# Final layer norm of the prompt: weighting half of the channels early and subtracting the mean on the tensor engine, with the sample tail rearranged to match

A Trainium2 kernel in raw Bass, reviewed for correctness before it was run.

## The reference

~~~python
import math
import jax, jax.numpy as jnp
from jax import lax
import numpy as np
D_MODEL = 1024
BATCH = 1
SEQ = 256
DEPTH = 2
DEC_BATCH = 8
DEC_SEQ = 1
PAST_LEN = 2048
PAGE_SIZE = 128
POOL_WIDTH = D_MODEL // 2
LRU_WIDTH = D_MODEL - POOL_WIDTH
MIX_WIDTH = POOL_WIDTH + LRU_WIDTH
IN_WIDTH = POOL_WIDTH + 2 * LRU_WIDTH
POOL_WINDOWS = (2, 4, 8, 16)
N_POOL_GROUPS = len(POOL_WINDOWS)
POOL_GROUP_DIM = POOL_WIDTH // N_POOL_GROUPS
POOL_BUF = max(POOL_WINDOWS) - 1
N_LRU_HEADS = 8
LRU_HEAD_DIM = LRU_WIDTH // N_LRU_HEADS
CONV_WIDTH = 4
LRU_C = 8.0
D_FF = 128 * int(round(8 * D_MODEL / 3 / 128))
N_MOD = 9
ALPHA = (2 * DEPTH) ** 0.25
BETA = (8 * DEPTH) ** -0.25
LN_EPS = 1e-5
kernel_name = "hybrid_pool_rglru_macaron_deepnorm_step"
def layer_norm(x, g, b):
    xf = x.astype(jnp.float32)
    mu = jnp.mean(xf, -1, keepdims=True)
    var = jnp.mean(jnp.square(xf - mu), -1, keepdims=True)
    y = (xf - mu) * lax.rsqrt(var + LN_EPS)
    return (y * g.astype(jnp.float32) + b.astype(jnp.float32)).astype(x.dtype)
def modulate(x, shift, scale):
    return x * (1.0 + scale[:, None, :]) + shift[:, None, :]
def swiglu(h, w_gu, w_down):
    gu = jnp.einsum('bld,df->blf', h, w_gu)
    g, u = jnp.split(gu, 2, axis=-1)
    return jnp.einsum('blf,fd->bld', jax.nn.silu(g) * u, w_down)
def pool_mixer(u, buf, pos0, w_pool, pool_scale):
    B, L, _ = u.shape
    z = jnp.concatenate([buf.astype(u.dtype), u], axis=1)
    cs = jnp.cumsum(z.astype(jnp.float32), axis=1)
    cs = jnp.pad(cs, ((0, 0), (1, 0), (0, 0)))
    end = cs[:, POOL_BUF + 1:]
    pos = pos0 + jnp.arange(L)
    means = []
    for g, w in enumerate(POOL_WINDOWS):
        sl = slice(g * POOL_GROUP_DIM, (g + 1) * POOL_GROUP_DIM)
        start = cs[:, POOL_BUF + 1 - w: POOL_BUF + 1 - w + L, sl]
        cnt = jnp.minimum(pos + 1, w).astype(jnp.float32)[None, :, None]
        means.append((end[..., sl] - start) / cnt)
    pooled = jnp.concatenate(means, axis=-1).astype(u.dtype) - u
    pooled = pooled.reshape(B, L, N_POOL_GROUPS, POOL_GROUP_DIM)
    y = jnp.einsum('blgc,gcd->blgd', pooled, w_pool).reshape(B, L, POOL_WIDTH)
    return y * pool_scale, z[:, -POOL_BUF:]
def causal_conv(v, buf, conv_w, conv_b):
    L = v.shape[1]
    z = jnp.concatenate([buf.astype(v.dtype), v], axis=1)
    y = conv_b + sum(z[:, k:k + L] * conv_w[k] for k in range(CONV_WIDTH))
    return y, z[:, -(CONV_WIDTH - 1):]
def rglru(xc, h0, w_a, b_a, w_x, b_x, lam):
    B, L, _ = xc.shape
    xh = xc.reshape(B, L, N_LRU_HEADS, LRU_HEAD_DIM)
    r = jax.nn.sigmoid(jnp.einsum('blhi,hij->blhj', xh, w_a).reshape(B, L, LRU_WIDTH) + b_a)
    i = jax.nn.sigmoid(jnp.einsum('blhi,hij->blhj', xh, w_x).reshape(B, L, LRU_WIDTH) + b_x)
    log_a = -LRU_C * r.astype(jnp.float32) * jax.nn.softplus(-lam.astype(jnp.float32))
    a = jnp.exp(log_a)
    mult = jnp.sqrt(-jnp.expm1(2.0 * log_a))
    bx = mult * (i * xc).astype(jnp.float32)
    def step(h, inp):
        a_t, b_t = inp
        h = a_t * h + b_t
        return h, h
    hT, hs = lax.scan(step, h0.astype(jnp.float32), (jnp.swapaxes(a, 0, 1), jnp.swapaxes(bx, 0, 1)))
    return jnp.swapaxes(hs, 0, 1).astype(xc.dtype), hT.astype(h0.dtype)
def layer(x, c, st_pool, st_conv, st_h, pos0,
          w_ada, b_ada, ffn1_wgu, ffn1_wdown, w_in, w_out, w_pool, pool_scale,
          conv_w, conv_b, w_rg_a, b_rg_a, w_rg_x, b_rg_x, lru_lambda,
          ffn2_wgu, ffn2_wdown, ln_g, ln_b):
    B = x.shape[0]
    mod = (jax.nn.silu(c) @ w_ada + b_ada).reshape(B, N_MOD, D_MODEL)
    s1, sc1, g1, s2, sc2, g2, s3, sc3, g3 = [mod[:, k] for k in range(N_MOD)]
    h = modulate(x, s1, sc1)
    x = layer_norm(ALPHA * x + 0.5 * (1.0 + g1)[:, None] * swiglu(h, ffn1_wgu, ffn1_wdown), ln_g[0], ln_b[0])
    h = modulate(x, s2, sc2)
    proj = jnp.einsum('bld,de->ble', h, w_in)
    u_pool = proj[..., :POOL_WIDTH]
    u_lru = proj[..., POOL_WIDTH:POOL_WIDTH + LRU_WIDTH]
    u_gate = proj[..., POOL_WIDTH + LRU_WIDTH:]
    y_pool, new_pool = pool_mixer(u_pool, st_pool, pos0, w_pool, pool_scale)
    xc, new_conv = causal_conv(u_lru, st_conv, conv_w, conv_b)
    y_lru, new_h = rglru(xc, st_h, w_rg_a, b_rg_a, w_rg_x, b_rg_x, lru_lambda)
    y_lru = y_lru * jax.nn.gelu(u_gate)
    mix = jnp.einsum('ble,ed->bld', jnp.concatenate([y_pool, y_lru], axis=-1), w_out)
    x = layer_norm(ALPHA * x + (1.0 + g2)[:, None] * mix, ln_g[1], ln_b[1])
    h = modulate(x, s3, sc3)
    x = layer_norm(ALPHA * x + 0.5 * (1.0 + g3)[:, None] * swiglu(h, ffn2_wgu, ffn2_wdown), ln_g[2], ln_b[2])
    return x, new_pool, new_conv, new_h
def setup_inputs(seed: int = 0) -> dict:
    key = jax.random.key(seed)
    ks = jax.random.split(key, 32)
    f32 = jnp.float32
    n = lambda k, s, sc: jax.random.normal(k, s, f32) * sc
    u = jax.random.uniform(ks[20], (DEPTH, LRU_WIDTH), f32, 0.9, 0.999)
    s = u ** (1.0 / LRU_C)
    lam = jnp.log(s) - jnp.log1p(-s)
    return {
        "x_prompt": n(ks[0], (BATCH, SEQ, D_MODEL), 1.0),
        "x_sample": n(ks[1], (DEC_BATCH, DEC_SEQ, D_MODEL), 1.0),
        "state_pool": n(ks[2], (DEPTH, DEC_BATCH, POOL_BUF, POOL_WIDTH), 1.0),
        "state_conv": n(ks[3], (DEPTH, DEC_BATCH, CONV_WIDTH - 1, LRU_WIDTH), 1.0),
        "state_rglru": n(ks[4], (DEPTH, DEC_BATCH, LRU_WIDTH), 0.5),
        "c_prompt": n(ks[5], (BATCH, D_MODEL), 1.0),
        "c_sample": n(ks[6], (DEC_BATCH, D_MODEL), 1.0),
        "w_ada": n(ks[7], (DEPTH, D_MODEL, N_MOD * D_MODEL), 0.1 * D_MODEL ** -0.5),
        "b_ada": n(ks[8], (DEPTH, N_MOD * D_MODEL), 0.01),
        "ffn1_wgu": n(ks[9], (DEPTH, D_MODEL, 2 * D_FF), D_MODEL ** -0.5),
        "ffn1_wdown": n(ks[10], (DEPTH, D_FF, D_MODEL), BETA * D_FF ** -0.5),
        "w_in": n(ks[11], (DEPTH, D_MODEL, IN_WIDTH), D_MODEL ** -0.5),
        "w_out": n(ks[12], (DEPTH, MIX_WIDTH, D_MODEL), BETA * MIX_WIDTH ** -0.5),
        "w_pool": n(ks[13], (DEPTH, N_POOL_GROUPS, POOL_GROUP_DIM, POOL_GROUP_DIM), POOL_GROUP_DIM ** -0.5),
        "pool_scale": 1.0 + n(ks[14], (DEPTH, POOL_WIDTH), 0.1),
        "conv_w": n(ks[15], (DEPTH, CONV_WIDTH, LRU_WIDTH), CONV_WIDTH ** -0.5),
        "conv_b": n(ks[16], (DEPTH, LRU_WIDTH), 0.01),
        "w_rg_a": n(ks[17], (DEPTH, N_LRU_HEADS, LRU_HEAD_DIM, LRU_HEAD_DIM), LRU_HEAD_DIM ** -0.5),
        "b_rg_a": n(ks[18], (DEPTH, LRU_WIDTH), 0.01),
        "w_rg_x": n(ks[19], (DEPTH, N_LRU_HEADS, LRU_HEAD_DIM, LRU_HEAD_DIM), LRU_HEAD_DIM ** -0.5),
        "b_rg_x": n(ks[21], (DEPTH, LRU_WIDTH), 0.01),
        "lru_lambda": lam,
        "ffn2_wgu": n(ks[22], (DEPTH, D_MODEL, 2 * D_FF), D_MODEL ** -0.5),
        "ffn2_wdown": n(ks[23], (DEPTH, D_FF, D_MODEL), BETA * D_FF ** -0.5),
        "ln_g": 1.0 + n(ks[24], (DEPTH, 3, D_MODEL), 0.02),
        "ln_b": n(ks[25], (DEPTH, 3, D_MODEL), 0.02),
    }
def reference(x_prompt, x_sample, state_pool, state_conv, state_rglru, c_prompt, c_sample,
              w_ada, b_ada, ffn1_wgu, ffn1_wdown, w_in, w_out, w_pool, pool_scale,
              conv_w, conv_b, w_rg_a, b_rg_a, w_rg_x, b_rg_x, lru_lambda,
              ffn2_wgu, ffn2_wdown, ln_g, ln_b):
    bp = x_prompt.shape[0]
    dt = x_prompt.dtype
    zero_pool = jnp.zeros((bp, POOL_BUF, POOL_WIDTH), dt)
    zero_conv = jnp.zeros((bp, CONV_WIDTH - 1, LRU_WIDTH), dt)
    zero_h = jnp.zeros((bp, LRU_WIDTH), dt)
    xp, xs = x_prompt, x_sample
    pool_p, conv_p, h_p, pool_s, conv_s, h_s = [], [], [], [], [], []
    for l in range(DEPTH):
        wl = (w_ada[l], b_ada[l], ffn1_wgu[l], ffn1_wdown[l], w_in[l], w_out[l], w_pool[l], pool_scale[l],
              conv_w[l], conv_b[l], w_rg_a[l], b_rg_a[l], w_rg_x[l], b_rg_x[l], lru_lambda[l],
              ffn2_wgu[l], ffn2_wdown[l], ln_g[l], ln_b[l])
        xp, npool, nconv, nh = layer(xp, c_prompt, zero_pool, zero_conv, zero_h, 0, *wl)
        pool_p.append(npool); conv_p.append(nconv); h_p.append(nh)
        xs, npool, nconv, nh = layer(xs, c_sample, state_pool[l], state_conv[l], state_rglru[l], PAST_LEN, *wl)
        pool_s.append(npool); conv_s.append(nconv); h_s.append(nh)
    return (xp, xs,
            jnp.stack(pool_p), jnp.stack(conv_p), jnp.stack(h_p),
            jnp.stack(pool_s), jnp.stack(conv_s), jnp.stack(h_s))
_drawn_inputs = setup_inputs
def setup_inputs(seed=0):
    import zlib
    import numpy as np
    out = dict(_drawn_inputs(seed))
    spreads = {}
    factors = {'b_rg_a': 26.194, 'b_rg_x': 8.0}
    for name, (base, spread) in spreads.items():
        noise = np.random.default_rng([zlib.crc32(name.encode()), seed]).standard_normal(out[name].shape)
        drawn = base * np.exp(spread * noise) if base else spread * noise
        out[name] = __import__('jax').numpy.asarray(drawn.astype(out[name].dtype))
    for name, factor in factors.items():
        out[name] = (out[name] * factor).astype(out[name].dtype)
    return out
~~~

## The kernel before

This version passed the check below.

Parts that the change does not touch are left out, as marked.

~~~python
from contextlib import ExitStack
import concourse.bass as bass
from concourse import mybir
from concourse.alu_op_type import AluOpType as ALU
ACT = mybir.ActivationFunctionType
F32 = mybir.dt.float32
F32R = mybir.dt.float32r
AX_X = mybir.AxisListType.X
P = 128
SLOTS = 3
ADA_SLOTS = 4
WINDOWS = (2, 4, 8, 16)
SIGMOID_AND_TANH, LOG_AND_EXP = 2, 6
class Own:
    def __init__(self, eng, sem):
        self.eng, self.sem, self.n = eng, sem, 0
    def did(self, ins):
        ins.then_inc(self.sem, 1)
        self.n += 1
    def wait(self):
        self.eng.wait_ge(self.sem, self.n)
    def then(self, ins):
        self.did(ins)
        self.wait()
def trunk(nc: bass.Bass, x_prompt, x_sample, state_pool, state_conv, state_rglru, c_prompt, c_sample,
          w_ada, b_ada, ffn1_wgu, ffn1_wdown, w_in, w_out, w_pool, pool_scale, conv_w, conv_b,
          w_rg_a, b_rg_a, w_rg_x, b_rg_x, lru_lambda, ffn2_wgu, ffn2_wdown, ln_g, ln_b,
          y_prompt, y_sample, pool_prompt, conv_prompt, h_prompt, pool_sample, conv_sample, h_sample):
    DEPTH, D, _ = w_in.shape
    TP = x_prompt.shape[1]
    B = x_sample.shape[0]
    T = TP + B
    DT = D // P
    FT = ffn1_wdown.shape[1] // P
    WT = pool_scale.shape[1] // P
    BUF = state_pool.shape[2]
    CW = conv_w.shape[1]
    NMOD = w_ada.shape[2] // D
    HD = w_rg_a.shape[2]
    C = 1 + B
    ALPHA = (2 * DEPTH) ** 0.25
    EPS = 1e-5 / ALPHA ** 2
    LRU_C = 8.0
    assert (DEPTH, TP, B, DT, FT, WT, CW, HD, BUF) == (2, 256, 8, 8, 21, 4, 4, 64, 15)
    UP_UNITS, DOWN_UNITS, IN_UNITS, OUT_UNITS = FT, 12, 6, 6
    UNITS = 2 * (UP_UNITS + DOWN_UNITS) + IN_UNITS + OUT_UNITS
    UP = (0, UP_UNITS + DOWN_UNITS + IN_UNITS + OUT_UNITS)
    DOWN = (UP[0] + UP_UNITS, UP[1] + UP_UNITS)
    IN = DOWN[0] + DOWN_UNITS
    OUT = IN + IN_UNITS
    ALL_UNITS = DEPTH * UNITS
    OUT_PLAN = [(0, 2, 0), (2, 3, 0), (5, 3, 0), (0, 2, 1), (2, 3, 1), (5, 3, 1)]
# ... lines 53 to 60 left out
    CHUNKS = 4
    HALVES = 2
    VECTORS = DEPTH * NMOD
    AFTER = {2: 11, 3: 16, 4: 21, 5: 26, 9: 57, 10: 65, 12: 85, 13: 93, 14: 101}
    FIRST_HALF = {AFTER[a]: a for a in AFTER}
    LOAD_BEHIND = {2: (11, 12), 3: (16, 17), 4: (21, 22), 5: (26, 27), 6: (32, 33), 7: (38, 38), 8: (46, 46),
                   9: (50, 51), 10: (63, 64), 11: (71, 72), 12: (82, 83), 13: (91, 92), 14: (99, 100), 15: (107, 108),
                   16: (116, 116), 17: (124, 124)}
    BEHIND = {}
# ... lines 70 to 72 left out
    TRIO = 3
    TRIO_PARTS = tuple((h, k, k + 1) for k in range(DT) for h in range(2))
    QUARTER = 2 * P
    SLICE = 4 * P
    SLICES = D // SLICE
    SLICE_TILES = SLICE // P
    PIECES = 2 * HALVES
    N_BIAS = 3
    N_ROWS = 9
    N_HEADS = 5
    STATS = 3 * DEPTH
    HALF = 4 * P
    BLOCKS = ((0, 0), (1, 0), (0, 1), (1, 1))
    MODS = 3 * DT + 2
    HIGHS = 3 * (DT + 1) + 2
    with ExitStack() as ctx:
        def sb(name, shape, dt=F32, c=ctx):
            return c.enter_context(nc.sbuf_tensor(name, shape, dt))
        def sem(name):
            return ctx.enter_context(nc.semaphore(name))
        raw = sb("raw", [P, SLOTS, 16 * P])
        w_hi = sb("w_hi", [P, SLOTS, 16 * P], F32R)
        w_lo = sb("w_lo", [P, SLOTS, 16 * P], F32R)
        ada_raw = sb("ada_raw", [P, ADA_SLOTS, 2 * D])
        x = sb("x", [P, DT, T])
        z = sb("z", [P, DT, T])
        with ExitStack() as c0:
            m_hi = sb("m_hi", [P, DT, T], F32R, c0)
        sqs = sb("sqs", [P, DT, T])
        with ExitStack() as c5:
            norm_rows = sb("norm_rows", [P, 2, D], c=c5)
        m_lo = sb("m_lo", [P, DT, T], F32R)
        with ExitStack() as c1:
            h_hi = sb("h_hi", [P, FT, T], F32R, c1)
            h_lo = sb("h_lo", [P, FT, T], F32R, c1)
        with ExitStack() as c2:
# ... lines 109 to 165 left out
        bank = [ctx.enter_context(nc.psum_tensor(f"bank{i}", [P, 512], F32)) for i in range(8)]
        MEAN, VAR = 4, 5
        ROWS = 2
        GATES = ((0, 0, 4), (0, 1, 5), (1, 0, 0), (1, 1, 1), (0, 2, 2), (0, 3, 3), (1, 2, 0), (1, 3, 1))
        def bias_mod(l):
            return pT[:, l, 0:NMOD * DT].rearrange("p (v m) -> p v m", v=NMOD)
        def ln_g_of(l, i):
            return pT[:, l, (NMOD + i) * DT:(NMOD + i + 1) * DT]
        def ln_b_of(l, i):
# ... lines 175 to 179 left out
        PSC, CB, BA, BX, LAM = 0, 5, 6, 7, 8
# ... lines 181 to 247 left out
        pool_mm = sem("pool_mm")
        ypool_done = sem("ypool_done")
        decay_done = sem("decay_done")
        ratio_ready = sem("ratio_ready")
        root_done = sem("root_done")
        ylru_done = sem("ylru_done")
        rows_out = sem("rows_out")
        rows_ready = sem("rows_ready")
        c_silu = sem("c_silu")
        init_out = sem("init_out")
        init_read = sem("init_read")
        init_read_act = sem("init_read_act")
        final_x = sem("final_x")
        fin_out = sem("fin_out")
        fin_read = sem("fin_read")
        samples_turned = sem("samples_turned")
        lam_ready = sem("lam_ready")
        lam_exp = sem("lam_exp")
        vector_steps = sem("vector_steps")
        trio_landed = [sem(f"trio_landed{i}") for i in range(len(TRIO_PARTS))]
        fourth_landed = sem("fourth_landed")
        trio_hi = sem("trio_hi")
        trio_lo = sem("trio_lo")
        mixed_sum = sem("mixed_sum")
        gu_view = [w.rearrange("l (k p) (h f c) -> l h f p k c", p=P, h=2, c=P) for w in (ffn1_wgu, ffn2_wgu)]
# ... lines 273 to 281 left out
        def landed(eng, g):
            if g == TRIO:
                eng.wait_ge(fourth_landed, 32)
            else:
                eng.wait_ge(w_landed[slot_of(g)], ((g - TRIO - 1) // SLOTS + 1) * 32)
        def unit(g):
            if g == TRIO:
                return z[:].rearrange("p m t -> p (m t)")[:, 0:16 * P], fourth_hi[:], fourth_lo[:]
            return raw[:, slot_of(g)], w_hi[:, slot_of(g)], w_lo[:, slot_of(g)]
        def trio_part(tile, h, k0, k1):
            first, n = h * DT * TRIO * P, TRIO * P
            return tile[:].rearrange("p s c -> p (s c)")[:, first + k0 * n:first + k1 * n]
        def store_samples(eng, h):
            eng.dma_start(y_sample[h * B // 2:(h + 1) * B // 2].rearrange("b o (m g j) -> g b (o m) j", g=4, j=32),
                          ys[:, 1, 32 * h:32 * (h + 1)]).then_inc(y_stored, 16)
        block = ctx.enter_context(nc.Block())
        @block.sync
        def _(sync):
            def load_unit(g):
                l, u, slot = g // UNITS, g % UNITS, slot_of(g)
                if g > 2 * TRIO:
                    ready(sync, g - SLOTS)
                elif g > TRIO:
                    sync.wait_ge(trio_lo, (11, 15, 16)[g - TRIO - 1])
                if u < DOWN[0] or UP[1] <= u < DOWN[1]:
                    f = int(u >= UP[1])
                    half = unit(g)[0].rearrange("p (h k c) -> p h k c", h=2, c=P)
                    for h in range(2):
                        sync.dma_start(half[:, h], gu_view[f][l, h, u - UP[f]])\
                            .then_inc(fourth_landed if g == TRIO else w_landed[slot], 16)
                elif u < IN or u >= DOWN[1]:
                    f = int(u >= DOWN[1])
# ... lines 314 to 339 left out
            def load_slice(i):
# ... lines 341 to 344 left out
                sync.dma_start(ada_raw[:, c].rearrange("p (k d) -> p k d", d=SLICE),
                               w_ada[0].rearrange("(h k p) d -> h p k d", h=HALVES, p=P)[h, :, :, first:first + SLICE])\
                    .then_inc(ada_landed[c], 16)
            sync.dma_start(x_rows[:], x_prompt.rearrange("o (a p) d -> p (o a) d", p=P)).then_inc(x_landed, 16)
            for q in range(SLICES):
                for i in range(PIECES * q, PIECES * (q + 1)):
# ... lines 351 to 358 left out
            for i, (a, h) in enumerate(BLOCKS):
                sync.wait_ge(y_ready, i + 1)
                sync.dma_start(y_view[:, a, h * HALF:(h + 1) * HALF], x_rows[:, a, h * HALF:(h + 1) * HALF])\
                    .then_inc(y_stored, 16)
# ... lines 363 to 366 left out
        def _(pool):
            pool.memset(ident[:], 0.0).then_inc(consts, 1)
            pool.memset(mean_w[:], 1.0 / D).then_inc(consts, 1)
            pool.memset(shift_w[:], 1.0 / (4 * P)).then_inc(consts, 1)
            pool.memset(cT[:], 0.0).then_inc(consts, 1)
# ... lines 372 to 445 left out
            for i, a in enumerate((ln_g, ln_b)):
                pool.dma_start(norm_rows[:, i], a[DEPTH - 1, 2:3].broadcast_to([P, D])).then_inc(norm_landed, 16)
            pool.wait_ge(stored, DEPTH * 2 * 16)
            pool.wait_ge(rows_stored, DEPTH * 6 * 16)
        N_CONSTS = 7 + WT + sum(w - 1 for w in WINDOWS)
        @block.tensor
        def _(pe):
# ... lines 453 to 485 left out
            def trio_products(k):
                pe.wait_ge(m_ready, k + 1)
                for h, done in ((0, gate_done), (1, units_done)):
                    pe.wait_ge(trio_lo, 2 * k + h + 1)
                    for u in range(TRIO):
                        hi, lo = (trio_part(w, h, k, k + 1)[:, u * P:(u + 1) * P] for w in (w_hi, w_lo))
                        product(bank[2 * u + h][:, 0:T], hi, lo, m_hi[:, k], m_lo[:, k], k == 0, k == DT - 1, done)
            def stat(out, w, src, start, stop):
                return pe.matmul(out[:, 0:T], w[:], src, start=start, stop=stop)
            def vector_half(a, h):
# ... lines 496 to 601 left out
            def down_phase(l, f):
                n = l * 3 + 2 * f
                h0_turn = (2 * l + f) * FT
                for pair in range(4):
                    for third in range(3):
# ... lines 607 to 622 left out
                        if pair == 2 and third == 0:
                            pe.wait_ge(first_sum, 2 * l + f + 1)
                            stat(bank[MEAN], shift_w, zsum[:], True, True).then_inc(shift_out, 1)
                        beside(g)
            def ffn_stats(l, f):
# ... lines 628 to 632 left out
                pe.wait_ge(evicted, n * DT + 8)
                stat(bank[MEAN], mean_w, z[:, 7], False, True).then_inc(mean_out, 1)
                pe.wait_ge(squared, s + 5)
                stat(bank[VAR], mean_w, sqs[:, 7], False, True).then_inc(var_out, 1)
            def token_sums(b, j, src):
                for a in range(TP // P):
                    mm = pe.matmul(bank[b][:, 2 * a + j:2 * a + j + 1], src[:, a * P:(a + 1) * P], mean_w[:, 0:1],
                                   start=True, stop=True)
                return mm
            def sample_sums(b, parts):
                for j, src in enumerate(parts):
                    mm = pe.matmul(bank[b][:, 0:B], mean_w[:], src[:, TP:T], start=j == 0, stop=j == 1)
                return mm
            def turn_tiles(h):
                for m in range(4):
                    for a in range(TP // P):
                        t = pe.transpose(bank[2 * h + a][:, m * P:(m + 1) * P], z[:, 4 * h + m, a * P:(a + 1) * P],
                                         ident[:])
                t.then_inc(fin_out, 1)
            def last_stats():
                n, s = STATS - 1, DEPTH * 15 - 5
                pe.wait_ge(seven_summed, 4 * DEPTH - 1)
                token_sums(MEAN, 0, zsum[:])
                turn_tiles(0)
                pe.wait_ge(evicted, n * DT + 8)
                token_sums(MEAN, 1, z[:, 7]).then_inc(mean_out, 1)
                turn_tiles(1)
                pe.wait_ge(seven_summed, 4 * DEPTH)
                token_sums(VAR, 0, sqs[:, 0])
                pe.wait_ge(squared, s + 5)
                token_sums(VAR, 1, sqs[:, 7]).then_inc(var_out, 1)
                sample_sums(6, (zsum[:], z[:, 7])).then_inc(sample_out, 1)
                sample_sums(7, (sqs[:, 0], sqs[:, 7])).then_inc(sample_out, 1)
            def mixer_stats(l):
                n, s = l * 3 + 1, l * 15 + 5
                pe.wait_ge(mixed_sum, l + 1)
                stat(bank[MEAN], mean_w, zsum[:], True, False)
                pe.wait_ge(evicted, n * DT + 7)
                stat(bank[MEAN], mean_w, z[:, 6], False, False)
                pe.wait_ge(evicted, n * DT + 8)
                stat(bank[MEAN], mean_w, z[:, 7], False, True).then_inc(mean_out, 1)
                turn_rows(l)
                for m in range(DT):
                    if m < 2 or m % 2 == 0:
                        pe.wait_ge(squared, s + (m + 1 if m < 2 else 2 + m // 2))
                    mm = stat(bank[VAR], mean_w, sq[:, m], m == 0, m == DT - 1)
                mm.then_inc(var_out, 1)
# ... lines 680 to 686 left out
            def mixer(l, vector):
# ... lines 688 to 697 left out
                for u in range(2, IN_UNITS):
                    if u == 5:
                        pe.wait_ge(heads_landed, (l + 1) * N_HEADS * 16)
                        for i, (kind, m, b) in enumerate(GATES):
# ... lines 702 to 707 left out
                            pe.matmul(bank[b][:, 0:T], wg[:, kind, m, :], xc[:, m, :],
                                      start=True, stop=True).then_inc(gate_mm, 1)
                        pe.wait_ge(sig_done, l * (2 * WT) + 2)
                    ready(pe, g0 + u)
# ... lines 712 to 760 left out
        def _(act):
# ... lines 762 to 766 left out
            def split(g):
# ... lines 768 to 773 left out
                src, hi, _ = unit(g)
                act.activation(hi[:, 0:n], src[:, 0:n], ACT.Copy).then_inc(hi_split, 1)
            def split_trio(i):
                act.wait_ge(trio_landed[i], 16)
                act.activation(trio_part(w_hi, *TRIO_PARTS[i]), trio_part(raw, *TRIO_PARTS[i]), ACT.Copy).then_inc(trio_hi, 1)
            def square(out, src, ready, count):
                act.wait_ge(ready, count)
                act.activation(out, src, ACT.Square).then_inc(squared, 1)
            def tables(which):
                act.add_instruction(mybir.InstLoadActFuncSet(name=nc.get_next_instruction_name(), ins=[], outs=[], act_func_set_id=which))
            def inverse_root(n, variance):
                act.activation(rstd[:], variance, ACT.Ln, bias=eps[:]).then_inc(std_ready, 1)
                act.wait_ge(std_ready, n + 1)
                act.activation(rstd[:], rstd[:], ACT.Exp, scale=-0.5).then_inc(rstd_ready, 1)
            def deviation(n):
                act.wait_ge(var_ready, n // 3 * 2 + n % 3 // 2 + 1)
                inverse_root(n, rstd[:])
            def last_deviation():
                prompt, samples = token_rstd[:, 0:2], token_rstd[:, 2:2 + B]
                act.wait_ge(token_var, 1)
                act.activation(prompt, prompt, ACT.Ln, bias=eps[:]).then_inc(std_ready, 1)
                act.wait_ge(std_ready, STATS)
                act.activation(prompt, prompt, ACT.Exp, scale=-0.5).then_inc(rstd_ready, 1)
                act.wait_ge(sample_out, 2)
                act.activation(h_full[:, 0:B], bank[6][:, 0:B], ACT.Square).then_inc(mean_squared, 1)
                act.wait_ge(sample_var, 1)
                act.activation(samples, samples, ACT.Ln, bias=eps[:]).then_inc(sample_std, 1)
                act.wait_ge(sample_std, 1)
                act.activation(samples, samples, ACT.Exp, scale=-0.5).then_inc(sample_rstd, 1)
            def mean_square(n):
                act.wait_ge(mean_out, n + 1)
                act.activation(h_full[:], bank[MEAN][:, 0:T], ACT.Square).then_inc(mean_squared, 1)
            def split_quarters(g, quarters):
                n = 4 * P
                landed(act, g)
                act.wait_ge(units_done, g - 2)
                src, hi, _ = unit(g)
# ... lines 811 to 813 left out
            def high(l, i):
                n = 3 * l + i - 1
                first = (l * 3 + i) * DT
                for m in range(DT):
# ... lines 818 to 820 left out
                    if m == 0:
                        act.wait_ge(sample_full, n + 1)
                        act.activation(m_hi[:, :, TP:T], sq[:, :, TP:T], ACT.Copy).then_inc(m_hi_done, 1)
                    if i < 2:
                        g = l * UNITS + (UP[0], IN)[i] + 2
# ... lines 826 to 831 left out
            def slice_high(q):
                split_trio(DT * q)
                split_trio(DT * q + 1)
                for m in range(SLICE_TILES * q, SLICE_TILES * (q + 1)):
                    act.wait_ge(tile_full, m + 1)
                    act.activation(m_hi[:, m], sq[:, m], ACT.Copy).then_inc(m_hi_done, 1)
                    if m % SLICE_TILES < SLICE_TILES - 1:
                        split_trio(2 * m + 2)
                        split_trio(2 * m + 3)
            def up_phase(l, f):
                for n in range(UP_UNITS):
# ... lines 843 to 849 left out
                    act.wait_ge(up_read, turn + 1)
                    act.activation(h_hi[:, n], h_full[:], ACT.Copy).then_inc(h_hi_done, 1)
            def down_phase(l, f):
                k, tiles = (2 * l + f) * 2, (l * 3 + 2 * f) * DT
                for i in range(DOWN_UNITS):
                    g = l * UNITS + DOWN[f] + i
                    split(g + 2)
                    if i == 1 and f == 0:
                        act.wait_ge(lam_ready, l + 1)
                        act.activation(sp[:, 4], sp[:, 3], ACT.Exp).then_inc(lam_exp, 1)
                    if i == 8:
                        square(sqs[:, 0:2], z[:, 0:2], centred, k + 1)
                        square(sqs[:, 2:4], z[:, 2:4], centred, k + 2)
                    if i == 9:
                        square(sqs[:, 4:6], z[:, 4:6], evicted, tiles + 6)
                tables(LOG_AND_EXP)
                square(sqs[:, 6], z[:, 6], evicted, tiles + 7)
                square(sqs[:, 7], z[:, 7], evicted, tiles + 8)
                if (l, f) == (DEPTH - 1, 1):
                    last_deviation()
                else:
                    mean_square(l * 3 + 2 * f)
                    deviation(l * 3 + 2 * f)
            def weigh_x(l, h):
                n = l * 3
                if l and not h:
                    act.wait_ge(x_ready, n * DT)
                for m in range(h * DT // 2, (h + 1) * DT // 2):
                    act.wait_ge(x_scaled, n * DT + m + 1)
                    act.activation(x[:, m], x[:, m], ACT.Identity, bias=ln_b_of(l, 0)[:, m:m + 1],
                                   scale=ln_g_of(l, 0)[:, m:m + 1]).then_inc(x_ready, 1)
            def mixer(l, vector):
                g0 = l * UNITS + IN
                for i in range(IN_UNITS):
                    if i == 4:
                        tables(SIGMOID_AND_TANH)
# ... lines 886 to 919 left out
                act.wait_ge(ypool_done, (l + 1) * WT)
                act.activation(m_hi[:, 0:WT], z[:, 0:WT], ACT.Copy).then_inc(m_hi_done, 1)
                g0 = l * UNITS + OUT
                split(g0 + 1)
# ... lines 924 to 929 left out
                act.wait_ge(ylru_done, l + 1)
                act.activation(m_hi[:, WT:], z[:, WT:], ACT.Copy).then_inc(m_hi_done, 1)
                for i in range(2, OUT_UNITS):
                    split(g0 + i + 2)
# ... lines 934 to 937 left out
                if l:
                    act.wait_ge(rows_stored, l * 6 * 16)
                act.activation(s_rows[0:96], bank[ROWS][0:96, :], ACT.Copy).then_inc(rows_ready, 1)
                act.wait_ge(var_out, l * 3 + 2)
                inverse_root(l * 3 + 1, bank[VAR][:, 0:T])
            for m in range(1, DT, 2):
                act.wait_ge(init_out, 2 + m)
                act.activation(x[:, m], bank[1 + m % 4][:, 0:T], ACT.Copy).then_inc(init_read_act, 1)
            for q in range(SLICES):
                slice_high(q)
# ... lines 948 to 963 left out
        def _(dve):
# ... lines 965 to 972 left out
            def split(g):
# ... lines 974 to 977 left out
                src, hi, lo = unit(g)
                dve.tensor_tensor(lo[:, 0:n], src[:, 0:n], hi[:, 0:n].bitcast(F32), ALU.subtract).then_inc(lo_split, 1)
            def split_trio(i):
                dve.wait_ge(trio_hi, i + 1)
                src, hi, lo = (trio_part(w, *TRIO_PARTS[i]) for w in (raw, w_hi, w_lo))
                dve.tensor_tensor(lo, src, hi.bitcast(F32), ALU.subtract).then_inc(trio_lo, 1)
            def split_columns(g, h):
                src, hi, lo = (w[:, h * 8 * P:(h + 1) * 8 * P] for w in unit(g))
# ... lines 986 to 992 left out
            def finish_vector(a):
# ... lines 994 to 997 left out
                dve.tensor_tensor(mod[:, v], turned[:].rearrange("p (m c) -> p m c", c=32)[:, :, 0:C],
                                  bias_mod(l)[:, v].unsqueeze(2).broadcast_to([P, DT, C]), ALU.add).then_inc(mod_read, 1)
                if v in (G1, G2, G3):
                    factor = (1.0 if v == G2 else 0.5) / ALPHA
# ... lines 1002 to 1006 left out
            def coefficients(l, i):
                shift, scale = ((S1, SC1), (S2, SC2), (S3, SC3))[i]
                norm = (l, i - 1) if i else (l - 1, 2)
                g, b = (a.unsqueeze(2).broadcast_to([P, DT, C]) for a in (ln_g_of(*norm), ln_b_of(*norm)))
                dve.wait_ge(mod_read, l * NMOD + scale - 1)
                own.wait()
                own.did(dve.tensor_tensor(coef[:, 0], mod[:, scale], g, ALU.mult))
                own.then(dve.tensor_tensor(coef[:, 1], mod[:, scale], b, ALU.mult))
# ... lines 1015 to 1059 left out
            def normalise(l, i, late):
# ... lines 1061 to 1067 left out
                def low(m):
                    dve.wait_ge(m_hi_done, first + (m + 2 if m else 1))
                    return dve.scalar_tensor_tensor(m_lo[:, m, 0:TP], sq[:, m, 0:TP], coef[:, 1, m, 0:1],
                                                    m_hi[:, m, 0:TP].bitcast(F32), ALU.add, ALU.subtract)
# ... lines 1072 to 1077 left out
                else:
                    own.then(dve.tensor_tensor(samples, samples, root, ALU.mult))
                dve.tensor_tensor(samples, samples, coef[:, 1, :, 1:C], ALU.add).then_inc(sample_full, 1)
                dve.wait_ge(sample_full, n + 1)
                own.did(low(0))
# ... lines 1083 to 1099 left out
            def negative_lambda(l):
                own.did(dve.tensor_scalar(sp[:, 2], q_of(l, LAM), -1.0, None, ALU.mult))
                own.wait()
                dve.tensor_tensor(sp[:, 3], sp[:, 2], q_of(l, LAM), ALU.min).then_inc(lam_ready, 1)
                dve.wait_ge(lam_ready, l + 1)
# ... lines 1105 to 1163 left out
            def down_phase(l, f):
                gate, k, n, s = (G1, G3)[f], 2 * l + f, l * 3 + 2 * f, l * 15 + f * 10
                nxt = (l, 1) if f == 0 else (l + 1, 0)
                for i in range(DOWN_UNITS):
# ... lines 1168 to 1184 left out
                    if i == 5:
# ... lines 1186 to 1188 left out
                        own.then(dve.tensor_tensor(zsum[:], zsum[:], z[:, 2], ALU.add))
                        dve.tensor_tensor(zsum[:], zsum[:], z[:, 3], ALU.add).then_inc(first_sum, 1)
                    if i == 7:
                        dve.wait_ge(shift_out, k + 1)
                        shift = wide(bank[MEAN][:, 0:T], 2)
                        for a in (0, 2):
                            dve.tensor_tensor(z[:, a:a + 2], z[:, a:a + 2], shift, ALU.subtract).then_inc(centred, 1)
                        for a in (4, 6):
                            own.did(dve.tensor_tensor(z[:, a:a + 2], x[:, a:a + 2], shift, ALU.subtract))
                    if i == 8:
                        dve.wait_ge(units_done, g + 1)
                        residual([(4, 0), (5, 1)], gate, z, evicted)
                        dve.wait_ge(evicted, n * DT + 6)
                        own.did(dve.tensor_tensor(zsum[:], z[:, 4], z[:, 5], ALU.add))
                    if i == 9 and (f == 0 or l + 1 < DEPTH):
                        coefficients(*nxt)
                    if i == 10:
                        dve.wait_ge(squared, s + 3)
                        for a in (2, 4):
                            own.then(dve.tensor_tensor(sqs[:, 0:2], sqs[:, 0:2], sqs[:, a:a + 2], ALU.add))
                        dve.tensor_tensor(sqs[:, 0], sqs[:, 0], sqs[:, 1], ALU.add).then_inc(sums_ready, 1)
                dve.wait_ge(tile_done, l * 7 + f * 6 + 1)
                residual([(6, 2)], gate, z, evicted)
                dve.wait_ge(evicted, n * DT + 7)
                dve.tensor_tensor(zsum[:], zsum[:], z[:, 6], ALU.add).then_inc(seven_summed, 1)
                dve.wait_ge(squared, s + 4)
                dve.wait_ge(sums_ready, k + 1)
                dve.tensor_tensor(sqs[:, 0], sqs[:, 0], sqs[:, 6], ALU.add).then_inc(seven_summed, 1)
                dve.wait_ge(units_done, l * UNITS + DOWN[f] + DOWN_UNITS)
                residual([(7, 3)], gate, z, evicted)
                if (l, f) != (DEPTH - 1, 1):
                    split_columns(l * UNITS + DOWN[f] + DOWN_UNITS + 1, 1).then_inc(lo_split, 1)
            def variance(l, i):
                n = l * 3 + i
                dve.wait_ge(mean_squared, n // 3 * 2 + n % 3 // 2 + 1)
                dve.wait_ge(var_out, n + 1)
                dve.tensor_tensor(rstd[:], bank[VAR][:, 0:T], h_full[:], ALU.subtract).then_inc(var_ready, 1)
                own.did(dve.tensor_tensor(z[:, :, TP:T], z[:, :, TP:T],
                                          bank[MEAN][:, TP:T].unsqueeze(1).broadcast_to([P, DT, B]), ALU.subtract))
                subtract_mean(0)
                own.wait()
                own.then(dve.tensor_tensor(sq[:, :, TP:T], z[:, :, TP:T], coef[:, 0, :, 1:C], ALU.mult))
                dve.wait_ge(less_mean, n * DT + 2)
            def mixer(l, vector):
# ... lines 1233 to 1236 left out
                def convolve(tiles):
                    for m in tiles:
                        own.did(dve.tensor_scalar(xc[:, m, 0:TP], ul[:, m, 0:TP], cwT[:, 0, m:m + 1],
                                                  cbT[:, m:m + 1], ALU.mult, ALU.add))
                    own.wait()
                    for k in range(1, CW):
                        for m in tiles:
# ... lines 1244 to 1247 left out
                            else:
                                own.did(o)
                        own.wait()
                def convolve_samples():
                    taps = cwT.rearrange("p k m -> p m k").unsqueeze(2).broadcast_to([P, WT, B, CW])
# ... lines 1253 to 1256 left out
                def window_sums():
                    own.wait()
                    dve.wait_ge(up_copied, l * 2 + 2)
                    own.then(dve.tensor_tensor(win_a[:, :, 1:TP + BUF], up[:, :, 1:TP + BUF],
# ... lines 1261 to 1265 left out
                def windows():
                    dve.wait_ge(x_ready, (l * 3 + 1) * DT)
                    own.wait()
                    own.did(dve.tensor_copy(us[:, l, :, :, BUF], up[:, :, BUF + TP:]))
                    for g, w in enumerate(WINDOWS):
                        sums = (win_a, win_b)[g % 2][:, g, BUF:BUF + TP]
                        own.did(dve.scalar_tensor_tensor(z[:, g, 0:TP], sums, 1.0 / w, up[:, g, BUF:BUF + TP],
                                                         ALU.mult, ALU.subtract))
                    own.wait()
                    for g, w in enumerate(WINDOWS):
                        own.did(dve.tensor_tensor(z[:, g, 0:16], (win_a, win_b)[g % 2][:, g, BUF:BUF + 16],
                                                  inv_head[:, g], ALU.mult))
                        own.did(dve.tensor_reduce(small[:, g], us[:, l, g, :, BUF + 1 - w:BUF + 1], AX_X, ALU.add))
                    own.wait()
                    own.did(dve.tensor_tensor(z[:, 0:WT, 0:16], z[:, 0:WT, 0:16], up[:, :, BUF:BUF + 16],
                                              ALU.subtract))
# ... lines 1282 to 1288 left out
                for i in range(4):
                    if i:
                        split(g0 + i + 2)
                    if i < 2:
                        dve.wait_ge(units_done, g0 + i + 1)
                        own.did(dve.tensor_copy(up[:, 2 * i, BUF:BUF + T], bank[2 * i][:, 0:T]))
                        dve.tensor_copy(up[:, 2 * i + 1, BUF:BUF + T], bank[2 * i + 1][:, 0:T]).then_inc(up_copied, 1)
                own.wait()
                dve.wait_ge(ul_copied, l * 2 + 1)
                convolve((0, 1))
# ... lines 1299 to 1324 left out
                own.then(dve.tensor_tensor(hs[:, :, TP:T], hs[:, :, TP:T], ig[:, :, TP:T], ALU.add))
                own.wait()
                finish_vector(vector + 1)
                dve.wait_ge(gelu_done, l + 1)
# ... lines 1329 to 1335 left out
                def residuals(tiles):
                    own.wait()
                    for m in tiles:
                        if m in (1, 4, 7):
# ... lines 1340 to 1343 left out
                        own.did(dve.scalar_tensor_tensor(z[:, m, 0:TP], bank[m][:, 0:TP], mod[:, G2, m, 0:1],
                                                         x[:, m, 0:TP], ALU.mult, ALU.add))
                    own.wait()
                    t = slice(tiles[0], tiles[-1] + 1)
                    dve.tensor_tensor(z[:, t, TP:T], stmp[:, t], x[:, t, TP:T], ALU.add).then_inc(evicted, len(tiles))
# ... lines 1349 to 1353 left out
                for m in range(2, 6):
# ... lines 1355 to 1358 left out
                    else:
                        dve.tensor_tensor(zsum[:], zsum[:], z[:, m], ALU.add).then_inc(mixed_sum, 1)
                residuals((6,))
                residuals((7,))
                coefficients(l, 2)
                dve.wait_ge(mean_out, n + 1)
                dve.wait_ge(evicted, (n + 1) * DT)
                for a, b in ((0, 1), (1, 2), (2, 4), (4, 6), (6, 8)):
# ... lines 1367 to 1372 left out
            take_bias(0, bank[5][:, 0:120])
            own.wait()
            for q in range(SLICES):
                slice_input(q)
# ... lines 1377 to 1385 left out
                split(l * UNITS + UP[1] + 2)
                up_phase(l, 1)
                down_phase(l, 1)
                if l + 1 < DEPTH:
                    variance(l, 2)
                    normalise(l, 2, (2, 4, 6))
                    split((l + 1) * UNITS + 2)
                    up_phase(l + 1, 0)
            n = STATS - 1
            weight_rows, bias_rows = norm_rows[:, 0], norm_rows[:, 1]
            def less_token_mean(a, h):
                c = slice(h * HALF, (h + 1) * HALF)
                dve.wait_ge(fin_out, h + 1)
                own.did(dve.scalar_tensor_tensor(x_rows[:, a, c], bank[2 * h + a][:], token_mean[:, a:a + 1],
                                                 weight_rows[:, c], ALU.subtract, ALU.mult))
            dve.wait_ge(mean_out, n + 1)
            own.then(dve.tensor_reduce(token_mean[:], bank[MEAN][:, 0:4].rearrange("p (a j) -> p a j", j=2), AX_X, ALU.add))
            dve.wait_ge(norm_landed, 32)
            for block in BLOCKS[0:3]:
                less_token_mean(*block)
            own.did(dve.tensor_tensor(spare[:], token_mean[:], token_mean[:], ALU.mult))
            dve.wait_ge(var_out, n + 1)
            own.then(dve.tensor_reduce(token_rstd[:, 0:2], bank[VAR][:, 0:4].rearrange("p (a j) -> p a j", j=2), AX_X, ALU.add))
            dve.tensor_tensor(token_rstd[:, 0:2], token_rstd[:, 0:2], spare[:], ALU.subtract).then_inc(token_var, 1)
            less_token_mean(*BLOCKS[3])
            dve.wait_ge(sample_out, 2)
            dve.wait_ge(mean_squared, 2 * DEPTH)
            samples = z[:, :, TP:T]
            weights, biases = (a.unsqueeze(2).broadcast_to([P, DT, B]) for a in (ln_g_of(DEPTH - 1, 2), ln_b_of(DEPTH - 1, 2)))
            own.did(dve.tensor_tensor(samples, samples, bank[6][:, 0:B].unsqueeze(1).broadcast_to([P, DT, B]), ALU.subtract))
            dve.tensor_tensor(token_rstd[:, 2:2 + B], bank[7][:, 0:B], h_full[:, 0:B], ALU.subtract).then_inc(sample_var, 1)
            own.wait()
            dve.wait_ge(rstd_ready, n + 1)
            own.then(dve.tensor_tensor(samples, samples, weights, ALU.mult))
            for i, (a, h) in enumerate(BLOCKS):
                c = slice(h * HALF, (h + 1) * HALF)
                dve.scalar_tensor_tensor(x_rows[:, a, c], x_rows[:, a, c], token_rstd[:, a:a + 1], bias_rows[:, c],
                                         ALU.mult, ALU.add).then_inc(y_ready, 1)
                if i == 0:
                    dve.wait_ge(sample_rstd, 1)
                    own.did(dve.tensor_tensor(samples, samples, token_rstd[:, 2:2 + B].unsqueeze(1).broadcast_to([P, DT, B]),
                                              ALU.mult))
                elif i == 1:
                    own.wait()
                    own.did(dve.tensor_tensor(ys[:, 0].rearrange("p (b m) -> p m b", m=DT), samples, biases, ALU.add))
                elif i == 2:
                    own.wait()
                    dve.transpose(ys[:, 1], ys[:, 0]).then_inc(samples_turned, 1)
_INS = ['x_prompt', 'x_sample', 'state_pool', 'state_conv', 'state_rglru', 'c_prompt', 'c_sample', 'w_ada', 'b_ada',
        'ffn1_wgu', 'ffn1_wdown', 'w_in', 'w_out', 'w_pool', 'pool_scale', 'conv_w', 'conv_b', 'w_rg_a', 'b_rg_a',
        'w_rg_x', 'b_rg_x', 'lru_lambda', 'ffn2_wgu', 'ffn2_wdown', 'ln_g', 'ln_b']
def kernel(**inputs):
# ... lines 1438 to 1448 left out
    for name in _INS:
        a = _np.ascontiguousarray(inputs[name])
        arrays[f"in_{name}_dram"] = a
        args.append(nc.dram_tensor(f"in_{name}_dram", a.shape, _mybir.dt.from_np(a.dtype), kind="ExternalInput").ap())
    for i, shape in enumerate(outs):
        args.append(nc.dram_tensor(f"out_{i}_dram", shape, _mybir.dt.float32, kind="ExternalOutput").ap())
# ... lines 1455 to 1458 left out
~~~

## The change

The change shortens the tail after the last matmul. For channels 0 to 511, the scalar engine multiplies `z` by the norm weight during the last down phase. The tensor engine then turns those tiles into PSUM and adds minus mean times weight there, through a K=96 product of high and low parts. The vector engine is left with one multiply-add per such block. The other half keeps the old path and now goes first, and the sample mean is read from the same statistic bank as the prompt mean.

~~~diff
--- before.py
+++ after.py
@@ -81,9 +81,9 @@
     N_ROWS = 9
     N_HEADS = 5
     STATS = 3 * DEPTH
     HALF = 4 * P
-    BLOCKS = ((0, 0), (1, 0), (0, 1), (1, 1))
+    BLOCKS = ((0, 1), (1, 1), (0, 0), (1, 0))
     MODS = 3 * DT + 2
     HIGHS = 3 * (DT + 1) + 2
     with ExitStack() as ctx:
         def sb(name, shape, dt=F32, c=ctx):
@@ -92,8 +92,10 @@
             return ctx.enter_context(nc.semaphore(name))
         raw = sb("raw", [P, SLOTS, 16 * P])
         w_hi = sb("w_hi", [P, SLOTS, 16 * P], F32R)
         w_lo = sb("w_lo", [P, SLOTS, 16 * P], F32R)
+        with ExitStack() as c7:
+            last_rows = sb("last_rows", [P, HALF], F32R, c7)
         ada_raw = sb("ada_raw", [P, ADA_SLOTS, 2 * D])
         x = sb("x", [P, DT, T])
         z = sb("z", [P, DT, T])
         with ExitStack() as c0:
@@ -256,9 +258,13 @@
         c_silu = sem("c_silu")
         init_out = sem("init_out")
         init_read = sem("init_read")
         init_read_act = sem("init_read_act")
-        final_x = sem("final_x")
+        weighed = sem("weighed")
+        rows_high = sem("rows_high")
+        rows_low = sem("rows_low")
+        mean_high = sem("mean_high")
+        mean_low = sem("mean_low")
         fin_out = sem("fin_out")
         fin_read = sem("fin_read")
         samples_turned = sem("samples_turned")
         lam_ready = sem("lam_ready")
@@ -290,8 +296,10 @@
             return raw[:, slot_of(g)], w_hi[:, slot_of(g)], w_lo[:, slot_of(g)]
         def trio_part(tile, h, k0, k1):
             first, n = h * DT * TRIO * P, TRIO * P
             return tile[:].rearrange("p s c -> p (s c)")[:, first + k0 * n:first + k1 * n]
+        weight_parts = last_rows[0:96]
+        mean_parts = h_hi[0:96, 17, 0:TP]
         def store_samples(eng, h):
             eng.dma_start(y_sample[h * B // 2:(h + 1) * B // 2].rearrange("b o (m g j) -> g b (o m) j", g=4, j=32),
                           ys[:, 1, 32 * h:32 * (h + 1)]).then_inc(y_stored, 16)
         block = ctx.enter_context(nc.Block())
@@ -642,28 +650,41 @@
             def sample_sums(b, parts):
                 for j, src in enumerate(parts):
                     mm = pe.matmul(bank[b][:, 0:B], mean_w[:], src[:, TP:T], start=j == 0, stop=j == 1)
                 return mm
-            def turn_tiles(h):
+            def turn_second():
                 for m in range(4):
                     for a in range(TP // P):
-                        t = pe.transpose(bank[2 * h + a][:, m * P:(m + 1) * P], z[:, 4 * h + m, a * P:(a + 1) * P],
-                                         ident[:])
+                        t = pe.transpose(bank[2 + a][:, m * P:(m + 1) * P], z[:, 4 + m, a * P:(a + 1) * P], ident[:])
                 t.then_inc(fin_out, 1)
+            def turn_first():
+                for m in range(4):
+                    for a in range(TP // P):
+                        pe.matmul(bank[a][:, m * P:(m + 1) * P], x[:, m, a * P:(a + 1) * P], ident[:],
+                                  start=m == 0, stop=False)
+            def take_means():
+                for a in range(TP // P):
+                    pe.matmul(bank[a][:], mean_parts[:, a * P:(a + 1) * P], weight_parts, start=False, stop=True)\
+                      .then_inc(fin_out, 1)
             def last_stats():
                 n, s = STATS - 1, DEPTH * 15 - 5
                 pe.wait_ge(seven_summed, 4 * DEPTH - 1)
-                token_sums(MEAN, 0, zsum[:])
-                turn_tiles(0)
+                stat(bank[MEAN], mean_w, zsum[:], True, False)
+                token_sums(7, 0, zsum[:])
                 pe.wait_ge(evicted, n * DT + 8)
-                token_sums(MEAN, 1, z[:, 7]).then_inc(mean_out, 1)
-                turn_tiles(1)
+                stat(bank[MEAN], mean_w, z[:, 7], False, True)
+                token_sums(7, 1, z[:, 7]).then_inc(mean_out, 1)
+                turn_second()
                 pe.wait_ge(seven_summed, 4 * DEPTH)
                 token_sums(VAR, 0, sqs[:, 0])
                 pe.wait_ge(squared, s + 5)
                 token_sums(VAR, 1, sqs[:, 7]).then_inc(var_out, 1)
-                sample_sums(6, (zsum[:], z[:, 7])).then_inc(sample_out, 1)
-                sample_sums(7, (sqs[:, 0], sqs[:, 7])).then_inc(sample_out, 1)
+                sample_sums(6, (sqs[:, 0], sqs[:, 7])).then_inc(sample_out, 1)
+                pe.wait_ge(weighed, 4)
+                turn_first()
+                pe.wait_ge(rows_low, 1)
+                pe.wait_ge(mean_low, 1)
+                take_means()
             def mixer_stats(l):
                 n, s = l * 3 + 1, l * 15 + 5
                 pe.wait_ge(mixed_sum, l + 1)
                 stat(bank[MEAN], mean_w, zsum[:], True, False)
@@ -789,14 +810,15 @@
                 act.wait_ge(var_ready, n // 3 * 2 + n % 3 // 2 + 1)
                 inverse_root(n, rstd[:])
             def last_deviation():
                 prompt, samples = token_rstd[:, 0:2], token_rstd[:, 2:2 + B]
+                act.wait_ge(mean_out, STATS)
+                act.activation(mean_parts, bank[MEAN][0:96, 0:TP], ACT.Copy, scale=-1.0).then_inc(mean_high, 1)
+                act.activation(h_full[:, 0:B], bank[MEAN][:, TP:T], ACT.Square).then_inc(mean_squared, 1)
                 act.wait_ge(token_var, 1)
                 act.activation(prompt, prompt, ACT.Ln, bias=eps[:]).then_inc(std_ready, 1)
                 act.wait_ge(std_ready, STATS)
                 act.activation(prompt, prompt, ACT.Exp, scale=-0.5).then_inc(rstd_ready, 1)
-                act.wait_ge(sample_out, 2)
-                act.activation(h_full[:, 0:B], bank[6][:, 0:B], ACT.Square).then_inc(mean_squared, 1)
                 act.wait_ge(sample_var, 1)
                 act.activation(samples, samples, ACT.Ln, bias=eps[:]).then_inc(sample_std, 1)
                 act.wait_ge(sample_std, 1)
                 act.activation(samples, samples, ACT.Exp, scale=-0.5).then_inc(sample_rstd, 1)
@@ -861,16 +883,25 @@
                         square(sqs[:, 0:2], z[:, 0:2], centred, k + 1)
                         square(sqs[:, 2:4], z[:, 2:4], centred, k + 2)
                     if i == 9:
                         square(sqs[:, 4:6], z[:, 4:6], evicted, tiles + 6)
+                    if (l, f) == (DEPTH - 1, 1) and i > 8:
+                        if i == 9:
+                            act.wait_ge(norm_landed, 32)
+                            act.activation(weight_parts, norm_rows[0:96, 0, 0:HALF], ACT.Copy, scale=1.0 / 32).then_inc(rows_high, 1)
+                        for m in range(2 * (i - 9), min(2 * (i - 8), 4)):
+                            weigh_last(m)
                 tables(LOG_AND_EXP)
                 square(sqs[:, 6], z[:, 6], evicted, tiles + 7)
                 square(sqs[:, 7], z[:, 7], evicted, tiles + 8)
                 if (l, f) == (DEPTH - 1, 1):
                     last_deviation()
                 else:
                     mean_square(l * 3 + 2 * f)
                     deviation(l * 3 + 2 * f)
+            def weigh_last(m):
+                act.activation(x[:, m, 0:TP], z[:, m, 0:TP], ACT.Copy, scale=ln_g_of(DEPTH - 1, 2)[:, m:m + 1])\
+                   .then_inc(weighed, 1)
             def weigh_x(l, h):
                 n = l * 3
                 if l and not h:
                     act.wait_ge(x_ready, n * DT)
@@ -1201,8 +1232,13 @@
                         dve.wait_ge(evicted, n * DT + 6)
                         own.did(dve.tensor_tensor(zsum[:], z[:, 4], z[:, 5], ALU.add))
                     if i == 9 and (f == 0 or l + 1 < DEPTH):
                         coefficients(*nxt)
+                    if i == 10 and (l, f) == (DEPTH - 1, 1):
+                        dve.wait_ge(rows_high, 1)
+                        part = weight_parts[32:64]
+                        dve.scalar_tensor_tensor(part, norm_rows[32:64, 0, 0:HALF], 1.0 / 32, part.bitcast(F32), ALU.mult, ALU.subtract)\
+                           .then_inc(rows_low, 1)
                     if i == 10:
                         dve.wait_ge(squared, s + 3)
                         for a in (2, 4):
                             own.then(dve.tensor_tensor(sqs[:, 0:2], sqs[:, 0:2], sqs[:, a:a + 2], ALU.add))
@@ -1394,34 +1430,40 @@
             n = STATS - 1
             weight_rows, bias_rows = norm_rows[:, 0], norm_rows[:, 1]
             def less_token_mean(a, h):
                 c = slice(h * HALF, (h + 1) * HALF)
-                dve.wait_ge(fin_out, h + 1)
+                dve.wait_ge(fin_out, 1)
                 own.did(dve.scalar_tensor_tensor(x_rows[:, a, c], bank[2 * h + a][:], token_mean[:, a:a + 1],
                                                  weight_rows[:, c], ALU.subtract, ALU.mult))
+            dve.wait_ge(norm_landed, 32)
             dve.wait_ge(mean_out, n + 1)
-            own.then(dve.tensor_reduce(token_mean[:], bank[MEAN][:, 0:4].rearrange("p (a j) -> p a j", j=2), AX_X, ALU.add))
-            dve.wait_ge(norm_landed, 32)
-            for block in BLOCKS[0:3]:
-                less_token_mean(*block)
+            own.then(dve.tensor_reduce(token_mean[:], bank[7][:, 0:4].rearrange("p (a j) -> p a j", j=2), AX_X, ALU.add))
             own.did(dve.tensor_tensor(spare[:], token_mean[:], token_mean[:], ALU.mult))
+            dve.wait_ge(mean_high, 1)
+            dve.wait_ge(mean_squared, 2 * DEPTH)
+            part = mean_parts[64:96]
+            dve.scalar_tensor_tensor(part, bank[MEAN][64:96, 0:TP], -1.0, part.bitcast(F32), ALU.mult, ALU.subtract)\
+               .then_inc(mean_low, 1)
+            less_token_mean(*BLOCKS[0])
             dve.wait_ge(var_out, n + 1)
             own.then(dve.tensor_reduce(token_rstd[:, 0:2], bank[VAR][:, 0:4].rearrange("p (a j) -> p a j", j=2), AX_X, ALU.add))
             dve.tensor_tensor(token_rstd[:, 0:2], token_rstd[:, 0:2], spare[:], ALU.subtract).then_inc(token_var, 1)
-            less_token_mean(*BLOCKS[3])
-            dve.wait_ge(sample_out, 2)
-            dve.wait_ge(mean_squared, 2 * DEPTH)
+            less_token_mean(*BLOCKS[1])
             samples = z[:, :, TP:T]
             weights, biases = (a.unsqueeze(2).broadcast_to([P, DT, B]) for a in (ln_g_of(DEPTH - 1, 2), ln_b_of(DEPTH - 1, 2)))
-            own.did(dve.tensor_tensor(samples, samples, bank[6][:, 0:B].unsqueeze(1).broadcast_to([P, DT, B]), ALU.subtract))
-            dve.tensor_tensor(token_rstd[:, 2:2 + B], bank[7][:, 0:B], h_full[:, 0:B], ALU.subtract).then_inc(sample_var, 1)
-            own.wait()
+            dve.wait_ge(sample_out, 1)
+            dve.tensor_tensor(token_rstd[:, 2:2 + B], bank[6][:, 0:B], h_full[:, 0:B], ALU.subtract).then_inc(sample_var, 1)
+            own.then(dve.tensor_tensor(samples, samples, bank[MEAN][:, TP:T].unsqueeze(1).broadcast_to([P, DT, B]), ALU.subtract))
             dve.wait_ge(rstd_ready, n + 1)
-            own.then(dve.tensor_tensor(samples, samples, weights, ALU.mult))
+            own.did(dve.tensor_tensor(samples, samples, weights, ALU.mult))
             for i, (a, h) in enumerate(BLOCKS):
                 c = slice(h * HALF, (h + 1) * HALF)
-                dve.scalar_tensor_tensor(x_rows[:, a, c], x_rows[:, a, c], token_rstd[:, a:a + 1], bias_rows[:, c],
-                                         ALU.mult, ALU.add).then_inc(y_ready, 1)
+                if h:
+                    block, scale = x_rows[:, a, c], token_rstd[:, a:a + 1]
+                else:
+                    dve.wait_ge(fin_out, 2 + a)
+                    block, scale = bank[a][:], token_rstd[:, a:a + 1]
+                dve.scalar_tensor_tensor(x_rows[:, a, c], block, scale, bias_rows[:, c], ALU.mult, ALU.add).then_inc(y_ready, 1)
                 if i == 0:
                     dve.wait_ge(sample_rstd, 1)
                     own.did(dve.tensor_tensor(samples, samples, token_rstd[:, 2:2 + B].unsqueeze(1).broadcast_to([P, DT, B]),
                                               ALU.mult))
~~~

## The check

The check is the build for the chip, then a run in the instruction-level simulator with its race detector on. The run must end, and the outputs must be finite and agree with the reference within bounds. The ways it can end:

A. it passes
B. a data race: two accesses to the same memory (SBUF, PSUM or DRAM) that nothing orders, a PSUM bank conflict among them
C. a semaphore race: a wait that different increments can meet, or an increment or clear that is not ordered with a wait and can change what the wait sees
D. deadlock or hang: instructions wait on each other for ever, whether the build finds the cycle, the simulator stops, or the run times out
E. NaN or inf turns up in an output or on the way
F. wrong values: finite, but they differ from the reference by more than the check allows
G. a read of memory that was never written or still holds another tile's data, or an access out of bounds
H. the build refuses the kernel: no space, an operand or instruction that the hardware rules do not allow, or a check of the builder such as low-precision accumulation
I. the chip stops the program with an error

## The review, before the run

**Mean product.** `mean_parts` holds high, high, low of -mean in its three 32-row groups. `weight_parts` holds high, low, high of w/32. Summing 32 equal rows per group gives hi·hi + hi·lo + lo·hi of -mean·w, and the sign agrees with `scale=-1.0`. Safe.

**Accumulation in banks 0 and 1.** Only `start=m == 0` clears the bank's bits. Tiles 1 to 3 land on clear bits and overwrite. `take_means` then finds all 512 columns set and adds. This follows the rule on the Trainium skill's PSUM page. Earlier readers of banks 0 to 3 are behind `evicted, n * DT + 8`.

**Bank MEAN.** The scalar engine reads it twice. The vector engine waits for `mean_high` and `mean_squared, 2 * DEPTH` before its own read, so the two never meet in the bank. Bank 7 is read after `mean_out`, bank 6 after `sample_out`, and PE writes neither later.

**Counts.**
- `fin_out` reaches 1 (`turn_second`), then 2 and 3 (`take_means`). The waits are 1 and `2 + a`.
- `weighed` gets 2 at i = 9 and 2 at i = 10, and PE waits for 4.
- `mean_squared` still ends at 4.
- `sample_out` is 1 against a wait of 1.
- `y_ready` follows the new `BLOCKS` on both sides.

**Reused memory.**
- `last_rows` lies over the start of `ada_raw`. The last modulation vector must be finished before the G3 residuals, and the scalar engine has waited for `centred` and `evicted` from those.
- `h_hi[0:96, 17]` is overwritten only after `mean_out`, behind the last down product. Its overlap with tiles in the omitted allocations cannot be seen.
- `x[:, 0:4, 0:TP]` is overwritten after `centred`, which follows the residuals that read it.

**Deadlock.** The scalar engine now waits for `norm_landed` inside the down phase. The pool code ahead of that load is omitted. The load needs only `m_lo` to be free, which holds once the up phase ends. No cycle is visible.

**Build.** Partition starts are 0, 32 and 64, and K is 96. The vector engine already writes F32R elsewhere. `ACT.Copy` with a per-partition scale is a small risk.

**The sample chain on the vector engine deserves the least trust.** The old code had `own.then(dve.tensor_tensor(samples, samples, weights, ALU.mult))`, which incremented `own` and waited for it. The new line is `own.did(...)`, which only increments.

The instructions that follow are:
1. `samples = samples * weights`, with no wait after it.
2. The `x_rows` multiply-add for block (0, 1). Here `h` is 1, so the `fin_out` wait is skipped.
3. `dve.wait_ge(sample_rstd, 1)`.
4. `samples = samples * token_rstd[:, 2:2 + B]`, which reads and rewrites the same `z[:, :, TP:T]`.

The wait in step 3 cannot order step 1 before step 4. `sample_rstd` comes from the scalar engine and depends on `sample_var`, which the vector engine raised before step 1. `rstd_ready` is waited for before step 1 as well. The next `own.wait()` stands at i == 1, one instruction too late.

Step 4 is therefore a read-after-write and write-after-write on one engine with no semaphore between them. The skill's VectorE page says such a dependency is not safe through queue order alone. It also reports that one intervening operation removed the stale reads it measured, so a chip might return correct values.

The check uses a race detector, however, and the surrounding code treats the wait as required even across an intervening operation. The `own.wait()` at i == 1 and i == 2 each follow a block operation, and `convolve` waits after every tap over several tiles. The simulator runs in order, so the values would be right and the race report would be the first failure.

Chances: A 10%, B 79%, C 1%, D 2%, E 1%, F 2%, G 1%, H 3%, I 1%.

Forecast: B

## The result

The version failed with a data race.

~~~text
RaceCondition: Single-core race (core 0)
READ(z) without proper synchronization with prior op WRITE(z) which is DVE instruction #957, but this READ is only synchronized with DVE instructions through #956.
Prior Instruction I-12543 : DVE TensorTensor wait:S[rstd_ready]>=6 out=[dt.float32@z_set+256:[[2112, 128], [264, 8], [1, 8]]] in=[dt.float32@z_set+256:[[2112, 128], [264, 8], [1, 8]], dt.float32@pT_set+208:[[240, 128], [1, 8], [0, 8]]] op=AluOpType.mult  update:S[vector_steps]++1
Current Instruction I-12546 : DVE TensorTensor wait:S[sample_rstd]>=1 out=[dt.float32@z_set+256:[[2112, 128], [264, 8], [1, 8]]] in=[dt.float32@z_set+256:[[2112, 128], [264, 8], [1, 8]], dt.float32@token_rstd_set+2:[[10, 128], [0, 8], [1, 8]]] op=AluOpType.mult  update:S[vector_steps]++1
~~~

## The repair

A later version passed the same check. Against the failing version:

~~~diff
--- before.py
+++ after.py
@@ -1458,18 +1458,19 @@
             for i, (a, h) in enumerate(BLOCKS):
                 c = slice(h * HALF, (h + 1) * HALF)
                 if h:
                     block, scale = x_rows[:, a, c], token_rstd[:, a:a + 1]
                 else:
                     dve.wait_ge(fin_out, 2 + a)
                     block, scale = bank[a][:], token_rstd[:, a:a + 1]
                 dve.scalar_tensor_tensor(x_rows[:, a, c], block, scale, bias_rows[:, c], ALU.mult, ALU.add).then_inc(y_ready, 1)
                 if i == 0:
+                    own.wait()
                     dve.wait_ge(sample_rstd, 1)
                     own.did(dve.tensor_tensor(samples, samples, token_rstd[:, 2:2 + B].unsqueeze(1).broadcast_to([P, DT, B]),
                                               ALU.mult))
                 elif i == 1:
                     own.wait()
                     own.did(dve.tensor_tensor(ys[:, 0].rearrange("p (b m) -> p m b", m=DT), samples, biases, ALU.add))
                 elif i == 2:
                     own.wait()
                     dve.transpose(ys[:, 1], ys[:, 0]).then_inc(samples_turned, 1)
~~~

## Why

**The fault.** Two successive vector-engine operations on `samples = z[:, :, TP:T]` have no wait between them that orders the second after the first. The first is the weight product, which the change turned from `own.then` into `own.did`:

`own.did(dve.tensor_tensor(samples, samples, weights, ALU.mult))`

`did` attaches an increment of the engine's own semaphore and counts it in `self.n`. It does not wait. `then` does both. The subtraction one step earlier became `own.then(...)`, which replaces the old `own.did(...)` and the separate `own.wait()` ahead of the product. The wait after the product was dropped.

**The order of events at the tail.**
1. The subtraction of `bank[MEAN][:, TP:T]` from `samples` is issued and waited for.
2. `dve.wait_ge(rstd_ready, n + 1)` passes. With `n = STATS - 1` and `STATS = 6`, the threshold is 6.
3. The weight product reads and rewrites `samples` and raises `vector_steps`. Nothing waits for it before step 5.
4. At `i == 0` the block is (0, 1), so `h` is 1. The multiply-add into `x_rows` raises only `y_ready`.
5. `dve.wait_ge(sample_rstd, 1)` passes, and the product with `token_rstd[:, 2:2 + B]` reads and rewrites `samples`.

The message names steps 3 and 5. The prior instruction waits on `rstd_ready>=6`, multiplies by `pT_set` and updates `vector_steps`. The current one waits on `sample_rstd>=1` and multiplies by `token_rstd_set`. Both use the same `z_set+256` pattern of 128 partitions, 8 tiles and 8 samples. The read is "only synchronized with DVE instructions through #956", one short of the write, #957. That fits #956 being the subtraction of step 1, although the message does not name #956.

**Why the wait in step 5 does not help.** `sample_rstd` is raised by the scalar engine after it waits for `sample_var`. The vector engine raises `sample_var` in the operation before the subtraction, ahead of step 3. The chain can therefore complete without the weight product having finished. `rstd_ready` is waited for before step 3. The next `own.wait()` in the code is under `i == 1`, after step 5.

**The repair.** It adds one line, `own.wait()`, at the start of the `i == 0` branch. No `own.did` lies between the weight product and that line, because the block operation counts on `y_ready`. The wait's threshold is therefore the count that includes the product's increment. The increment is attached to the product itself, so the wait orders its write before both the read and the write of step 5. This is a real ordering and not a way to silence the check. The first block operation still goes ahead of the wait.

The repair changes nothing else. The later version passed with the accumulation in banks 0 and 1, the 96-row mean product, the reuse of `h_hi` and `last_rows`, and the new `BLOCKS` order as they stood. Those parts have nothing to do with this failure. Going back to `own.then` on the weight product would order the same pair; not run.

**What is not settled.** The failing run stopped at the race report, so it does not show whether its output values were right.

## On a chip

The evidence does not settle whether a chip would show wrong values. The Trainium skill's VectorE page says queue order alone does not make a same-engine read-after-write safe, yet it also reports that one intervening vector operation removed the stale reads it measured, and the code has one here, the multiply-add into `x_rows`. The harm is therefore possible but not shown, and on the measured cases the sample output could well have come out right.

## The review in hindsight

The review named the fault, the pair of instructions and the letter. The deciding step was asking what the wait in between proves: "`sample_rstd` comes from the scalar engine and depends on `sample_var`, which the vector engine raised before step 1." That rules out the one wait that looks as if it might order the two products, and the same was done for `rstd_ready`.

One phrase is loose. It says the next `own.wait()` at `i == 1` is "one instruction too late". It stands after the second product and also after the block operation of `i == 1`, so the gap is slightly wider. The conclusion does not change.

The claim that "the values would be right" in the simulator was not tested, because the run ended at the report. The doubts it raised about `ACT.Copy` with a per-partition scale and about `norm_landed` are closed for this check by the passing later version, which kept those lines.

## What to carry to other kernels

When a change moves or drops a wait along a chain of in-place operations on one engine, list every operation on that buffer again and find the wait between each neighbouring pair. A wait on another engine's semaphore counts only if the increment it waits for cannot come before the operation in question has completed, so trace the semaphore back to what raised it. An operation in between on other data did not satisfy the race detector here, whatever a chip may tolerate.
